# A change to a kernel

A Trainium2 kernel in Tile. Each change is traced through the code before it is run; then its result is given, and at the end why.

## The inputs

From the reference program:

~~~python
D_MODEL = 1024
BATCH = 1
SEQ = 256
DEPTH = 2
CHUNK = 64
Q_BLOCK = 128
HEAD_DIM = 64
D_MIX = D_MODEL
A_HEADS = 6
A_LEFT_CHUNKS = 8
A_REL_MAX = 128
A_NUM_REL = CHUNK + A_REL_MAX
B_HEADS = 5
IDX_HEADS = 8
IDX_DIM = 32
TOPK_MAX = 256
C_HEADS = 5
C_Q_RANK = 384
C_KV_RANK = 256
C_NOPE = 64
C_ROPE = 32
C_V = 64
D_FF = 2816
ROPE_THETA = 10000.0
EPS = 1e-6
NEG = -1e30
A_W = A_HEADS * HEAD_DIM
B_W = B_HEADS * HEAD_DIM
C_W = C_HEADS * C_V
IN_SIZES = (A_W, A_W, A_W, B_W, B_W, B_W, IDX_HEADS * IDX_DIM, IDX_DIM, IDX_HEADS,
            C_Q_RANK, C_KV_RANK, C_ROPE)
D_IN = 3 * A_W + 3 * B_W + IDX_HEADS * IDX_DIM + IDX_DIM + IDX_HEADS + C_Q_RANK + C_KV_RANK + C_ROPE
DEPTH_2 = 1
CTX_LEN = 256
GRID_W = 64
ML_WIDTH = D_MODEL // 2
ML_HEADS = 4
ML_HEAD_DIM = ML_WIDTH // ML_HEADS
ML_CHUNK = 128
GLA_WIDTH = D_MODEL - ML_WIDTH
GLA_HEADS = 4
GLA_DV = GLA_WIDTH // GLA_HEADS
GLA_KEY_WIDTH = GLA_WIDTH // 2
GLA_DK = GLA_KEY_WIDTH // GLA_HEADS
GLA_RANK = 16
def setup_inputs(seed=0):
    out = dict(first_inputs(seed))
    for name, value in second_inputs(seed + 1).items():
        if name != "x":
            out[name + "_2"] = value
    return out
def setup_inputs(seed=0):
    import zlib
    import numpy as np
    out = dict(_drawn_inputs(seed))
    spreads = {}
    factors = {'a_rel_bias': 3.405,
     'c_q_norm': 8.0,
     'c_kv_norm': 6.835,
     'ffn2_norm': 3.423,
     'b_mod_2': 2.813,
     'norm1_g_2': 7.836,
     'ml_norm_g_2': 64.0,
     'gla_alpha_b_2': 7.131,
     'gla_norm_g_2': 21.65,
     'norm2_g_2': 52.08,
     'norm_f_g_2': 8.463,
     'ml_conv_w_2': 6.406}
    for name, (base, spread) in spreads.items():
        noise = np.random.default_rng([zlib.crc32(name.encode()), seed]).standard_normal(out[name].shape)
        drawn = base * np.exp(spread * noise) if base else spread * noise
        out[name] = jnp.asarray(drawn.astype(out[name].dtype))
    for name, factor in factors.items():
        out[name] = (out[name] * factor).astype(out[name].dtype)
    return out
~~~

## The kernel

This version passes the check below. Parts that the changes do not touch are left out, as marked.

~~~python
from contextlib import ExitStack
import numpy as np
import concourse.bass as bass
import concourse.tile as tile
from concourse import mybir
F32 = mybir.dt.float32
F32R = mybir.dt.float32r
I32 = mybir.dt.int32
U32 = mybir.dt.uint32
U8 = mybir.dt.uint8
AF = mybir.ActivationFunctionType
OP = mybir.AluOpType
AX = mybir.AxisListType
D, T, FF = 1024, 256, 2816
KT, FT = D // 128, FF // 128
AH, BH, CH, IH = 6, 5, 5, 8
EPS = 1e-6
NEG = -1e30
LOW = -3e38
def tiles_of(w, cols):
    w = np.asarray(w)
    kt = w.shape[0] // 128
    w = np.concatenate([w, np.zeros((w.shape[0], 1), w.dtype)], axis=1).reshape(kt, 128, -1)
    return w[:, :, np.asarray(cols)].transpose(1, 2, 0, 3)
def span(a, n=128):
    return list(range(a, a + n))
def rows_of(w):
    w = np.asarray(w)
    return w.reshape(-1, 128, w.shape[1]).transpose(1, 0, 2)
def col_of(v):
    return np.asarray(v).reshape(-1, 128).T
OFF = {}
_o = 0
for _n, _s in (("aq", 384), ("ak", 384), ("av", 384), ("bq", 320), ("bk", 320), ("bv", 320), ("iq", 256),
               ("ik", 32), ("iw", 8), ("cq", 384), ("ckv", 256), ("kr", 32)):
    OFF[_n] = _o
    _o += _s
def win_tiles():
    o = OFF
    ik, kr = span(o["ik"], 32), span(o["kr"], 32)
    t0 = ik + ik + kr + ik
# ... lines 42 to 49 stand in the diff
    c, s = np.cos(ang).T, np.sin(ang).T
    n = 128 // d
    return (np.concatenate([c, c] * n, 0).astype(np.float32), np.concatenate([-s, s] * n, 0).astype(np.float32))
# ... lines 53 to 57 left out
def block1_arrays(i):
    f = lambda n: np.asarray(i[n])
    a = {}
    for n in ("ffn1", "ffn2"):
        g, u, d = f(n + "_w_gate"), f(n + "_w_up"), f(n + "_w_down")
        ff = [span(128 * j) for j in range(FT)]
        a[n + "_gu"] = np.stack([
            np.stack([tiles_of(g[l], ff), tiles_of(u[l], ff)], 2).transpose(1, 0, 2, 3, 4).reshape(FT, 128, 2048)
            for l in range(2)])
        a[n + "_d"] = np.stack([
            tiles_of(d[l], [span(128 * m) for m in range(KT)]).transpose(1, 0, 2, 3).reshape(KT, 128, 2, 1408)
            .transpose(0, 2, 1, 3).reshape(2 * KT, 128, 1408) for l in range(2)])
    w = f("w_in")
    wt = win_tiles()
    a["win"] = np.stack([
        np.concatenate([tiles_of(w[l], wt), np.zeros((128, 1, KT, 128), np.float32)], 1)
        .reshape(128, 10, 2048).transpose(1, 0, 2) for l in range(2)])
    av = np.stack([rows_of(w[l][:, OFF["av"]:OFF["av"] + 384]) for l in range(2)])
    bv = np.stack([rows_of(np.concatenate([w[l][:, OFF["bv"]:OFF["bv"] + 320], w[l][:, OFF["iw"]:OFF["iw"] + 8]], 1))
                   for l in range(2)])
    a["win_av"] = av.reshape(2, 128, 2, 4 * 384).transpose(0, 2, 1, 3)
    a["win_bv"] = bv.reshape(2, 128, 2, 4 * 328).transpose(0, 2, 1, 3)
    hq = []
    for h in range(CH):
        c = span(96 * h)
# ... lines 83 to 91 stand in the diff
    ok = np.concatenate([k[:, :128] // 64 <= q // 64, k // 64 <= (q + 128) // 64], 1)
    mask = np.where(ok, np.float32(0), np.float32(NEG)).astype(np.float32)
    rb = f("a_rel_bias")[:, :, np.clip(rel, -63, 128) + 63]
    a["abias"] = np.where(ok, rb, np.float32(NEG)).astype(np.float32).transpose(0, 2, 1, 3)
    a["xT"] = f("x")[0].T.reshape(KT, 128, T).transpose(1, 0, 2).reshape(128, KT * T)
    c64, s64 = rope_table(64)
# ... lines 98 to 107 stand in the diff
               ("gr", 512), ("glr", 32)):
    OFF2[_n] = _o
    _o += _s
# ... lines 111 to 118 left out
                g[32 * d + 16 + r] = glr + 16 * d + r
    return g
def block2_arrays(i):
# ... lines 122 to 128 stand in the diff
    tl += [t("gr", j) for j in range(4)] + [[-1] * 128]
    w = f("w_in")[0]
    a["win2"] = tiles_of(w, tl).reshape(128, 11, 2048).transpose(1, 0, 2)
    a["win2_v"] = np.stack([rows_of(w[:, o[n]:o[n] + 512]).reshape(128, 2, 2048).transpose(1, 0, 2) for n in ("mv", "gv")])
    a["wout2"] = tiles_of(f("w_out")[0], [span(128 * m) for m in range(KT)]).reshape(128, 4, 2048).transpose(1, 0, 2)
    a["wq"] = tiles_of(f("peer_wq")[0], [span(128 * m) for m in range(16)]).reshape(128, 8, 2048).transpose(1, 0, 2)
    a["keysT"] = f("peer_keys")[0].transpose(0, 3, 1, 2).reshape(8, 128, 256)
    a["ut"] = f("peer_u")[0].reshape(128, 64, 2, KT, 128).transpose(1, 4, 2, 3, 0).reshape(64, 128, 2048)
    a["vt"] = f("peer_v")[0].reshape(128, 64, 2048).transpose(1, 0, 2)
    a["ctxT"] = f("ctx")[0].T.reshape(KT, 128, T).transpose(1, 0, 2).reshape(128, KT * T)
# ... lines 139 to 141 left out
    gb = np.append(f("ml_gate_b")[0], np.float32(0))[gate_rows(0, None)].reshape(128, 1)
# ... lines 143 to 151 left out
    outer = [("ident", np.eye(128, dtype=np.float32)),
# ... lines 153 to 155 left out
    parts = [("lr", lr.reshape(128, 512)), ("gb", gb), ("ab", col_of(f("gla_alpha_b")[0])),
# ... lines 157 to 161 left out
class W:
    def __init__(self, k, src, cols, cut):
        self.cut, self.H, self.L = cut, [], []
        for o in range(0, cols, cut):
            n = min(cut, cols - o)
            raw = k.wp.tile([128, 1024], F32, name="raw", tag="raw", bufs=5)
            k.nc.sync.dma_start(raw[:, :n], src[:, o:o + n])
            H = k.wp.tile([128, 1024], F32R, name="wH", tag="wH", bufs=3)
# ... lines 170 to 174 left out
    def at(self, c, n=128):
        i, c = divmod(c, self.cut)
        return self.H[i][:, c:c + n], self.L[i][:, c:c + n]
class K:
# ... lines 179 to 181 left out
    def wchunk(self, src, cols, cut=None):
        return W(self, src, cols, cut or cols // 2)
    def mm3(self, out, w, c, x, k, first, last, skip=False):
        mm = self.nc.tensor.matmul
        (H, L), (xH, xL) = w.at(c), x
        mm(out, H, xH[:, k], start=first, stop=False, skip_group_check=skip)
        mm(out, H, xL[:, k], start=False, stop=False, skip_group_check=skip)
        mm(out, L, xH[:, k], start=False, stop=last, skip_group_check=skip)
    def mm3t(self, out, x, k, t, w, c, n, first, last, pick=lambda v: v):
        mm = self.nc.tensor.matmul
        (H, L), (xH, xL) = w.at(c, n), x
        s = slice(128 * t, 128 * t + 128)
        mm(out, xH[:, k, s], pick(H), start=first, stop=False)
# ... lines 195 to 207 stand in the diff
        a = self.sp.tile([128, n], F32, name="ra", tag="ra", bufs=2)
        v.tensor_scalar(a.bitcast(I32), m.bitcast(I32), 1, None, op0=OP.logical_shift_right)
        v.tensor_scalar(y.bitcast(I32), a.bitcast(I32), -1, 0x5f3759df, op0=OP.mult, op1=OP.add)
        for _ in range(3):
            v.tensor_tensor(a, y, y, op=OP.mult)
            v.scalar_tensor_tensor(a, a, -0.5, m, op0=OP.mult, op1=OP.mult)
# ... lines 214 to 239 stand in the diff
        H = pool.tile([128, kt, T], F32R, name=tag + "H", tag=tag + "H", bufs=1)
        L = pool.tile([128, kt, T], F32R, name=tag + "L", tag=tag + "L", bufs=1)
        for k in range(kt):
            nc.scalar.activation(H[:, k], x[:, k], AF.Copy, scale=g[:, k:k + 1])
            nc.vector.scalar_tensor_tensor(L[:, k], x[:, k], g[:, k:k + 1], H[:, k].bitcast(F32),
                                           op0=OP.mult, op1=OP.subtract)
        return H, L
    def c(self, name, a=None, b=None):
        for seg, t in self.consts:
            if name in seg:
                o, n = seg[name]
                return t[:, o + (a or 0):o + (n if b is None else b)]
    def load_consts(self, pool, i):
        ap = self.ap["cst%d" % i]
# ... lines 254 to 260 stand in the diff
        with self.tc.tile_pool(name="ffn", bufs=1) as fp:
            hH = fp.tile([128, FT, T], F32R, name="hH")
            hL = fp.tile([128, FT, T], F32R, name="hL")
            for j in range(FT):
                w = self.wchunk(self.ap[name + "_gu"][l, j], 2048)
                p = self.bank().rearrange("p (a t) -> p a t", a=2)
                for a in range(2):
                    for k in range(KT):
                        self.mm3(p[:, a], w, (a * KT + k) * 128, xs, k, k == 0, k == KT - 1)
                gu = fp.tile([128, 2, T], F32, name="gu", bufs=2)
                nc.vector.tensor_tensor(gu, p, rb[:, None, :].to_broadcast([128, 2, T]), op=OP.mult)
                s = fp.tile([128, T], F32, name="s", bufs=2)
                nc.scalar.activation(s, gu[:, 0], AF.Silu)
                h = fp.tile([128, T], F32, name="h", bufs=2)
# ... lines 275 to 280 stand in the diff
                    w = self.wchunk(self.ap[name + "_d"][l, 2 * m + half], 1408, 768)
                    for k in range(11):
                        self.mm3(p, w, k * 128, (hH, hL), 11 * half + k, half + k == 0, half * 11 + k == FT - 1)
                nc.vector.scalar_tensor_tensor(x[:, m], p, 0.5, x[:, m], op0=OP.mult, op1=OP.add)
    def rope(self, dst, src, n, tab, rows=slice(0, 128), split=None):
# ... lines 286 to 288 left out
        for a in range(0, n, 2):
            b = min(n, a + 2)
            p = self.bank("at").rearrange("p (a t) -> p a t", a=2)[rows, :b - a]
# ... lines 292 to 294 left out
            bc = lambda v: v[rows, None, :].to_broadcast([hi - lo, b - a, T])
            nc.vector.tensor_tensor(t1, src[rows, a:b], bc(co), op=OP.mult)
            nc.vector.tensor_tensor(t2, p, bc(si), op=OP.mult)
            if split is None:
                nc.vector.tensor_tensor(dst[rows, a:b], t1, t2, op=OP.add)
            else:
# ... lines 301 to 307 stand in the diff
        mx = self.kp.tile([128, 4], F32, name="mx", bufs=4)
        for t, c in ((0, slice(0, 128)), (1, slice(128, 384))):
            nc.vector.tensor_tensor_reduce(out=z[:, c], in0=s[:, c], in1=bias[:, c], scale=1.0, scalar=LOW,
                                           op0=OP.add, op1=OP.max, accum_out=mx[:, t:t + 1])
        nm = self.kp.tile([128, 2], F32, name="nm", bufs=4)
        nc.vector.tensor_scalar(nm, mx[:, :2], -scale, None, op0=OP.mult)
        e = self.kp.tile([128, 384], F32, name="e", bufs=3)
        sm = self.kp.tile([128, 2], F32, name="sm", bufs=4)
        for t, c in ((0, slice(0, 128)), (1, slice(128, 384))):
            nc.scalar.activation(e[:, c], z[:, c], AF.Exp, bias=nm[:, t:t + 1], scale=scale,
                                 accum_out=sm[:, t:t + 1])
        rs = self.kp.tile([128, 2], F32, name="rs", bufs=4)
# ... lines 320 to 326 stand in the diff
        nc.scalar.activation(et, pt[:, :384], AF.Copy)
        nc.tensor.matmul(o, v(0), et[:, :256], start=True, stop=False)
        nc.tensor.matmul(o[:, 128:], v(1), et[:, 256:], start=False, stop=True)
    def mixer(self, l):
        nc, x = self.nc, self.x
        xs = self.split_scaled(x, self.c("g_mix", KT * l, KT * l + KT), KT)
# ... lines 333 to 340 stand in the diff
            for a in range(n):
                for k in range(KT):
                    self.mm3(p[:, a], w, (a * KT + k) * 128, xs, k, k == 0, k == KT - 1)
            return p
        def mul(out, p):
            nc.vector.tensor_tensor(out, p, rb[:, None, :].to_broadcast([128, out.shape[1], T]), op=OP.mult)
        ix = kp.tile([128, 3, T], F32, name="ix")
        cq = kp.tile([128, 3, T], F32, name="cq")
        ckv = kp.tile([128, 2, T], F32, name="ckv")
        bq = kp.tile([128, 2, T], F32, name="bq")
        bk = kp.tile([128, 2, T], F32, name="bk")
        b4 = kp.tile([128, 1, T], F32, name="b4")
        mul(ix[:, 0:2], pair(0))
        p = pair(1)
# ... lines 355 to 358 left out
        kr = kp.tile([128, T], F32, name="kr")
        nc.vector.tensor_copy(kr[64:96], ixr[64:96, 0])
        nc.vector.tensor_copy(ixr[64:96, 0], ixr[32:64, 0])
        def tokmajor(src, n, outw):
            ps = [self.bank() for _ in range(2)]
            for c in range(2):
                w = self.wchunk(self.ap[src][l, c], 4 * n)
                for k in range(4):
                    for t in range(2):
                        self.mm3t(ps[t][:, :n], xs, 4 * c + k, t, w, k * n, n, c + k == 0, c * 4 + k == KT - 1)
            for t in range(2):
                nc.scalar.activation(outw[:, t], ps[t][:, :n], AF.Copy, scale=rc[:, t:t + 1])
        bv = kp.tile([128, 2, 328], F32, name="bv")
# ... lines 372 to 374 left out
        sc = kp.tile([128, 384], F32, name="sc")
        for h in range(IH):
            r = slice(32 * (h % 4), 32 * (h % 4) + 32)
            d = self.bank("at")
# ... lines 379 to 382 left out
            nc.scalar.activation(rl, d[:, :384], AF.Relu, scale=32 ** -0.5)
            for t, c in ((0, slice(0, 128)), (1, slice(128, 384))):
                nc.vector.scalar_tensor_tensor(sc[:, c], rl[:, c], iw[:, t, h:h + 1],
                                               self.c("mask")[:, c] if h == 0 else sc[:, c],
                                               op0=OP.mult, op1=OP.add)
        p = pair(2)
        mul(cq[:, 1:3], p)
# ... lines 390 to 406 stand in the diff
        bkr = kp.tile([128, 2, T], F32, name="bkr")
        self.rope(bqr, bq, 2, "64")
        self.rope(bkr, bk, 2, "64")
        ak = kp.tile([128, 3, T], F32, name="ak")
        aq = kp.tile([128, 3, T], F32, name="aq")
        p = pair(6)
        mul(b4, p[:, 0:1])
        mul(ak[:, 0:1], p[:, 1:2])
        q4 = kp.tile([64, T], F32, name="q4")
        k4 = kp.tile([64, T], F32, name="k4")
        def put(a, t1, t2):
            nc.vector.tensor_tensor(q4, t1[0:64, 0], t2[0:64, 0], op=OP.add)
            nc.vector.tensor_tensor(k4, t1[64:128, 0], t2[64:128, 0], op=OP.add)
        self.rope(None, b4, 1, "64", split=put)
        wq = self.wchunk(self.ap["uq"][l], 1920, 1024)
        wk = self.wchunk(self.ap["ukv"][l], 1280)
        qc = kp.tile([128, CH, T], F32, name="qc")
        kc = kp.tile([128, CH, T], F32, name="kc")
        for h in range(CH):
            p = self.bank().rearrange("p (a t) -> p a t", a=2)
            for k in range(3):
                self.mm3(p[:, 0], wq, (h * 3 + k) * 128, qs, k, k == 0, k == 2)
            for k in range(2):
                self.mm3(p[:, 1], wk, k * 640 + h * 128, ks, k, k == 0, k == 1)
            nc.vector.tensor_tensor(qc[:96, h], p[:96, 0], rq[:96], op=OP.mult)
            nc.vector.tensor_tensor(kc[:64, h], p[:64, 1], rk[:64], op=OP.mult)
            nc.gpsimd.tensor_copy(kc[64:96, h], kr[64:96])
        vc = kp.tile([128, 2, 320], F32, name="vc")
        for t in range(2):
            p = self.bank()
            for k in range(2):
                self.mm3t(p[:, :320], ks, k, t, wk, k * 640, 640, k == 0, k == 1,
# ... lines 439 to 498 stand in the diff
        a = self.sp.tile([128, KT], F32, name="mA", tag="mA", bufs=2)
        nc.vector.scalar_tensor_tensor(a, sc, 1.0, g, op0=OP.add, op1=OP.mult)
        H = self.bp.tile([128, KT, T], F32R, name="xH", tag="xH", bufs=1)
        L = self.bp.tile([128, KT, T], F32R, name="xL", tag="xL", bufs=1)
        for k in range(KT):
            t = self.kp.tile([128, T], F32, name="mt", tag="mt", bufs=2)
            nc.vector.scalar_tensor_tensor(t, x[:, k], a[:, k:k + 1], rb, op0=OP.mult, op1=OP.mult)
            if dst is None:
                nc.scalar.activation(H[:, k], t, AF.Identity, bias=sh[:, k:k + 1])
                nc.vector.scalar_tensor_tensor(L[:, k], t, sh[:, k:k + 1], H[:, k].bitcast(F32), op0=OP.add,
                                               op1=OP.subtract)
            else:
                nc.scalar.activation(dst[:, k], t, AF.Identity, bias=sh[:, k:k + 1])
                nc.scalar.activation(H[:, k], dst[:, k], AF.Copy)
# ... lines 513 to 525 left out
        nc.scalar.activation(y, p, AF.Copy, scale=cw(1))
# ... lines 527 to 540 left out
        nc.scalar.activation(e, e, AF.Exp, scale=-1.0)
        nc.scalar.activation(e, e, AF.Ln, bias=1.0)
        nc.vector.tensor_tensor(dst, dst, e, op=OP.subtract)
    def side(self, xs, lat):
        nc, kp = self.nc, self.kp
        s = {}
        G = kp.tile([128, T], F32, name="G")
# ... lines 548 to 571 left out
        be = kp.tile([64, 2], F32, name="be")
# ... lines 573 to 576 left out
        ms, Ms = [], []
# ... lines 578 to 592 left out
        at = lambda d, j: (slice(32 * d, 32 * d + 32), slice(128 * (j ^ d), 128 * (j ^ d) + 128))
# ... lines 594 to 605 left out
        ab = kp.tile([128, 2, 64], F32, name="abc")
# ... lines 607 to 665 left out
        for n in range(2):
            ps = [self.bank() for _ in range(2)]
# ... lines 668 to 689 left out
        kt = kp.tile([128, 2, 4, 128], F32, name="kt", tag="C4")
# ... lines 691 to 735 left out
        for a in range(2):
            qs = [self.bank("at").rearrange("p (d c e) -> p d c e", d=2, c=2) for _ in range(2)]
            order = [[(3 - c if d else c) for c in range(4)] for d in range(2)]
# ... lines 739 to 747 left out
            for d in range(2):
                q = lambda c: qs[c % 2][:, d, c // 2]
                if lat:
                    nc.scalar.activation(SS[:, a, d, order[d][0]], self.S[a, d], AF.Copy)
                    for n in range(3):
                        c = order[d][n]
                        nc.vector.scalar_tensor_tensor(SS[:, a, d, order[d][n + 1]], SS[:, a, d, c],
                                                       eb[:, d, a, c:c + 1], q(c), op0=OP.mult, op1=OP.add)
                else:
                    S = self.g2.tile([128, 128], F32, name="S%d%d" % (a, d))
                    self.S[a, d] = S
                    nc.vector.tensor_copy(S, q(order[d][0]))
                    for c in order[d][1:]:
                        nc.vector.scalar_tensor_tensor(S, S, eb[:, d, a, c:c + 1], q(c), op0=OP.mult, op1=OP.add)
# ... lines 762 to 764 left out
    def norm_heads(self, h, dst, g, gate):
        nc, kp = self.nc, self.kp
        ss = kp.tile([128, 2, 4], F32, name="hss", bufs=2)
        for t in range(2):
# ... lines 769 to 775 stand in the diff
                nc.vector.tensor_scalar(h[:, t, n], h[:, t, n], r[:, 4 * t + n:4 * t + n + 1], None, op0=OP.mult)
        for n in range(4):
            q = self.bank("at")
            for t in range(2):
                nc.tensor.transpose(q[:, 128 * t:128 * t + 128], h[:, t, n], self.ident)
            y = kp.tile([128, T], F32, name="hy", bufs=2)
            nc.vector.scalar_tensor_tensor(y, q[:, :T], g[:, n:n + 1], gate[:, n], op0=OP.mult, op1=OP.mult)
            nc.scalar.activation(H[:, n], y, AF.Copy)
            nc.vector.tensor_tensor(L[:, n], y, H[:, n].bitcast(F32), op=OP.subtract)
    def mlstm_out(self, s, dst):
        nc, kp = self.nc, self.kp
# ... lines 787 to 789 left out
        for h in range(4):
# ... lines 791 to 795 left out
            for d in range(2):
# ... lines 797 to 804 left out
                sc = kp.tile([128, 2, 128], F32, name="msc", bufs=3)
# ... lines 806 to 834 left out
        nc, kp = self.nc, self.kp
# ... lines 836 to 893 left out
    def peer(self, dbg):
# ... lines 895 to 899 left out
        with ExitStack() as es:
# ... lines 901 to 903 left out
            G = []
# ... lines 905 to 920 left out
            with tc.tile_pool(name="route", bufs=1) as kp:
# ... lines 922 to 939 left out
                    s = kp.tile([128, 2, 2, 128], F32, name="ps", bufs=2)
# ... lines 941 to 962 left out
            G.append(op2.tile([128, 128 - N0, T], F32, name="G"))
# ... lines 964 to 992 left out
            acc = []
# ... lines 994 to 1012 left out
        with tc.tile_pool(name="end", bufs=1) as kp:
# ... lines 1014 to 1020 left out
            rb, _ = self.stats(x, KT, D)
# ... lines 1022 to 1024 left out
    def choose(self, kp, s, best, ij, i16):
# ... lines 1026 to 1042 left out
        for a in range(2):
            oh = kp.tile([128, 16, 16], F32, name="oh", bufs=2)
            v.tensor_tensor(oh, hlf[:, a, :, None].to_broadcast([128, 16, 16]),
                            i16[:, None, :].to_broadcast([128, 16, 16]), op=OP.is_equal)
            v.tensor_tensor(oh, oh, f16[:, a, None, :].to_broadcast([128, 16, 16]), op=OP.mult)
            v.tensor_reduce(out=ij[a], in_=oh, op=OP.add, axis=AX.X)
    def latents(self, dbg):
        tc, nc, x = self.tc, self.nc, self.x
        g = lambda j: self.mod[:, 8 * j:8 * j + 8, 0]
        gc = lambda j: self.mod[:, 8 * j:8 * j + 8, 1]
        rb, _ = self.stats(x, KT, D)
        for k in range(KT):
            nc.vector.scalar_tensor_tensor(x[:, k], x[:, k], self.c("g_fin", k, k + 1), rb, op0=OP.mult, op1=OP.mult)
        self.C = []
# ... lines 1057 to 1063 stand in the diff
            self.side(xs, False)
        with tc.tile_pool(name="lat", bufs=1) as self.kp:
            xs = self.modnorm(x, self.c("g1"), g(1), g(0))
            s = self.side(xs, True)
            oH = self.bp.tile([128, KT, T], F32R, name="xH", tag="xH", bufs=1)
            oL = self.bp.tile([128, KT, T], F32R, name="xL", tag="xL", bufs=1)
            self.mlstm_out(s, (oH, oL))
            self.gla_out(s, (oH, oL))
            for c in range(4):
                p = self.pair2(self.ap["wout2"][c], (oH, oL))
                for a in range(2):
                    k = 2 * c + a
                    nc.vector.scalar_tensor_tensor(x[:, k], p[:, a], g(2)[:, k:k + 1], x[:, k], op0=OP.mult, op1=OP.add)
        if dbg: nc.sync.dma_start(dbg[6], x)
        nc.sync.dma_start(self.xd, x)
        with tc.tile_pool(name="h2", bufs=1) as self.kp:
            self.h2 = self.modnorm(x, self.c("g2"), g(4), g(3))
    def run(self, dbg, part=None):
        tc, nc = self.tc, self.nc
        with ExitStack() as es:
            self.sp = es.enter_context(tc.tile_pool(name="s", bufs=1))
# ... lines 1085 to 1117 stand in the diff
        seg[n] = (o, v.shape[1])
# ... lines 1119 to 1129 stand in the diff
def kernel(**inputs):
    import concourse.bacc as bacc
    from concourse.bass_utils import run_bass_kernel_spmd
    arrays, segs = all_arrays(inputs)
    nc = bacc.Bacc("TRN2", target_bir_lowering=False, num_devices=1)
    ap = {n: nc.dram_tensor(n, v.shape, mybir.dt.from_np(v.dtype), kind="ExternalInput").ap() for n, v in arrays.items()}
# ... lines 1136 to 1139 left out
    y = r.results[0]["out"].reshape(128, KT, T).transpose(2, 1, 0).reshape(1, T, D)
    return np.ascontiguousarray(y)
~~~

## The check

Each version is built for the chip and then run in the instruction-level simulator with its race detector on. The run must end, and the outputs must be finite and agree with the reference within bounds. A version can fail by a data race, a semaphore race, a deadlock, NaN or inf, wrong values, a read of memory that it has not written, or a refusal by the build. The simulator fills memory that was never written with NaN and refuses most reads of bytes that still belong to an earlier tile. Tile gives a tile its slot at its first write; tiles of one tag take their slots in the order in which the code first writes them, while other ready work may be reordered; a deadlock over slots is found when the kernel is built.

## Change 1, to the kernel above

~~~diff
--- before.py
+++ after.py
@@ -42,8 +42,8 @@
     b4 = span(o["bq"] + 256, 64) + span(o["bk"] + 256, 64)
     return [t0, span(o["iq"]), span(o["iq"] + 128), span(o["cq"]), span(o["cq"] + 128), span(o["cq"] + 256),
             span(o["ckv"]), span(o["ckv"] + 128), span(o["bq"]), span(o["bq"] + 128), span(o["bk"]),
-            span(o["bk"] + 128), b4, span(o["ak"]), span(o["ak"] + 128), span(o["ak"] + 256),
-            span(o["aq"]), span(o["aq"] + 128), span(o["aq"] + 256)]
+            span(o["bk"] + 128), b4, span(o["ak"]), span(o["aq"]), span(o["ak"] + 128), span(o["aq"] + 128),
+            span(o["ak"] + 256), span(o["aq"] + 256)]
 def rope_table(d):
     inv = np.float32(10000.0) ** (-np.arange(0, d, 2, dtype=np.float32) / np.float32(d))
     ang = np.arange(T, dtype=np.float32)[:, None] * inv.astype(np.float32)[None, :]
@@ -83,9 +83,12 @@
         hq.append([v if v < 480 else -1 for v in c])
     a["uq"] = np.stack([tiles_of(f("c_w_uq")[l], hq).reshape(128, 1920) for l in range(2)])
     a["ukv"] = np.stack([rows_of(f("c_w_ukv")[l]).reshape(128, 1280) for l in range(2)])
-    a["wout"] = np.stack([
-        tiles_of(f("w_out")[l], [span(128 * m) for m in range(KT)]).reshape(128, 4, 2048).transpose(1, 0, 2)
-        for l in range(2)])
+    wo = []
+    for l in range(2):
+        t = tiles_of(f("w_out")[l], [span(128 * m) for m in range(KT)])
+        wo.append(np.concatenate([t[:, :6, 3:].reshape(128, -1), t[:, :6, :3].reshape(128, -1),
+                                  t[:, 6:, 3:].reshape(128, -1), t[:, 6:, :3].reshape(128, -1)], 1))
+    a["wout"] = np.stack(wo)
     q = np.arange(128)[:, None]
     k = np.arange(256)[None, :]
     rel = np.concatenate([q - k[:, :128], q + 128 - k], 1)
@@ -98,10 +101,10 @@
     c32, s32 = rope_table(32)
     parts = [("cos64", c64), ("sin64", s64), ("cos32", c32), ("sin32", s32), ("sw64", swap_matrix(64)),
              ("sw32", swap_matrix(32)), ("mask", mask),
-             ("g_ffn1", col_of(f("ffn1_norm"))), ("g_mix", col_of(f("mix_norm"))),
-             ("g_ffn2", col_of(f("ffn2_norm"))), ("g_cq", col_of(f("c_q_norm"))),
-             ("g_ckv", col_of(f("c_kv_norm"))), ("g_fin", col_of(f("final_norm")))]
-    return a, parts
+             ("g_cq", col_of(f("c_q_norm"))), ("g_ckv", col_of(f("c_kv_norm")))]
+    gains = [("g_ffn1", col_of(f("ffn1_norm"))), ("g_mix", col_of(f("mix_norm"))),
+             ("g_ffn2", col_of(f("ffn2_norm"))), ("g_fin", col_of(f("final_norm")))]
+    return a, gains, parts
 OFF2 = {}
 _o = 0
 for _n, _s in (("mq", 512), ("mk", 512), ("mv", 512), ("mo", 512), ("mg", 16), ("gq", 256), ("gk", 256), ("gv", 512),
@@ -122,7 +125,7 @@
     f = lambda n: np.asarray(i[n + "_2"])
     o = OFF2
     a = {}
-    a["wmod"] = (rows_of(f("w_mod")[0]).reshape(128, 4, 2, 12, 512).transpose(3, 1, 0, 2, 4).reshape(12, 4, 128, 1024))
+    a["wmod"] = f("w_mod")[0].reshape(KT, 128, 6 * D)
     t = lambda n, j: span(o[n] + 128 * j)
     tl = [gate_rows(o["mg"], o["glr"]), t("gk", 0), t("gk", 1)] + [t("mk", j) for j in range(4)]
     tl += [t("gq", 0), t("gq", 1)] + [t("mq", j) for j in range(4)] + [t("mo", j) for j in range(4)]
@@ -195,13 +198,7 @@
         mm(out, xH[:, k, s], pick(L), start=False, stop=False)
         mm(out, xL[:, k, s], pick(H), start=False, stop=last)
     def bank(self, name="mm"):
-        return self.ps.tile([128, 512], F32, name=name, tag=name, bufs=4)
-    def rsqrt(self, ss, n, dim):
-        nc = self.nc
-        v = nc.vector
-        m = self.sp.tile([128, n], F32, name="rm", tag="rm", bufs=2)
-        v.tensor_scalar(m, ss, 1.0 / dim, EPS, op0=OP.mult, op1=OP.add)
-        return self.rsqrt_of(m, n)
+        return self.ps.tile([128, 512], F32, name=name, tag=name, bufs=self.banks[name])
     def rsqrt_of(self, m, n):
         v = self.nc.vector
         y = self.sp.tile([128, n], F32, name="ry", tag="ry", bufs=2)
@@ -214,26 +211,36 @@
             v.scalar_tensor_tensor(y, a, 1.5, y, op0=OP.add, op1=OP.mult)
         return y
     def stats(self, x, kt, dim, tag="rb"):
+        return self.stats_many(((x, kt, dim, tag),))[0]
+    def stats_many(self, items):
         nc = self.nc
-        sq = self.qp.tile([128, KT, T], F32, name="sq", tag="sq", bufs=1)
-        nc.scalar.activation(sq[:, :kt], x[:, :kt], AF.Square)
-        n = kt
-        while n > 1:
-            h = n // 2
-            nc.vector.tensor_tensor(sq[:, :h], sq[:, :h], sq[:, n - h:n], op=OP.add)
-            n -= h
-        p = self.bank("at")
-        for t in range(2):
-            nc.tensor.matmul(p[:, t:t + 1], sq[:, 0, 128 * t:128 * t + 128], self.ones[:, :1], start=True, stop=True)
-        r = self.rsqrt(p[:, :2], 2, dim)
-        rc = self.sp.tile([128, 2], F32, name=tag + "c", tag=tag + "c", bufs=1)
-        nc.vector.tensor_copy(rc, r)
-        q = self.bank("at")
-        for t in range(2):
-            nc.tensor.transpose(q[:, 128 * t:128 * t + 128], rc[:, t:t + 1].to_broadcast([128, 128]), self.ident)
-        rb = (self.bp if tag == "rb" else self.kp).tile([128, T], F32, name=tag, tag=tag, bufs=1)
-        nc.scalar.activation(rb, q[:, :T], AF.Copy)
-        return rb, rc
+        n = len(items)
+        m = self.sp.tile([128, 2 * n], F32, name="rm", tag="rm", bufs=2)
+        for i, (x, kt, dim, tag) in enumerate(items):
+            sq = self.qp.tile([128, KT, T], F32, name="sq", tag="sq", bufs=1)
+            for a in range(0, kt, 2):
+                b = min(kt, a + 2)
+                nc.scalar.activation(sq[:, a:b], x[:, a:b], AF.Square)
+                if a:
+                    nc.vector.tensor_tensor(sq[:, :b - a], sq[:, :b - a], sq[:, a:b], op=OP.add)
+            nc.vector.tensor_tensor(sq[:, 0], sq[:, 0], sq[:, 1], op=OP.add)
+            p = self.bank("at")
+            for t in range(2):
+                nc.tensor.matmul(p[:, t:t + 1], sq[:, 0, 128 * t:128 * t + 128], self.ones[:, :1], start=True, stop=True)
+            nc.vector.tensor_scalar(m[:, 2 * i:2 * i + 2], p[:, :2], 1.0 / dim, EPS, op0=OP.mult, op1=OP.add)
+        r = self.rsqrt_of(m, 2 * n)
+        out = []
+        for i, (x, kt, dim, tag) in enumerate(items):
+            pool = self.bp if tag == "rb" else self.kp
+            rc = pool.tile([128, 2], F32, name=tag + "c", tag=tag + "c", bufs=1)
+            nc.vector.tensor_copy(rc, r[:, 2 * i:2 * i + 2])
+            q = self.bank("at")
+            for t in range(2):
+                nc.tensor.transpose(q[:, 128 * t:128 * t + 128], rc[:, t:t + 1].to_broadcast([128, 128]), self.ident)
+            rb = pool.tile([128, T], F32, name=tag, tag=tag, bufs=1)
+            nc.scalar.activation(rb, q[:, :T], AF.Copy)
+            out.append((rb, rc))
+        return out
     def split_scaled(self, x, g, kt, tag="x"):
         nc = self.nc
         pool = self.bp if tag == "x" else self.kp
@@ -254,7 +261,7 @@
         t = pool.tile([128, ap.shape[1]], F32, name="cst%d" % i)
         self.nc.sync.dma_start(t, ap)
         self.consts.append((self.segs[i], t))
-    def ffn(self, name, l):
+    def ffn(self, name, l, side=iter(())):
         nc, x = self.nc, self.x
         xs = self.split_scaled(x, self.c("g_" + name, KT * l, KT * l + KT), KT)
         rb, _ = self.stats(x, KT, D)
@@ -275,6 +282,7 @@
                 nc.vector.tensor_tensor(h, s, gu[:, 1], op=OP.mult)
                 nc.scalar.activation(hH[:, j], h, AF.Copy)
                 nc.vector.tensor_tensor(hL[:, j], h, hH[:, j].bitcast(F32), op=OP.subtract)
+                next(side, None)
             for m in range(KT):
                 p = self.bank()[:, :T]
                 for half in range(2):
@@ -301,7 +309,7 @@
                 split(a, t1, t2)
     def head(self, q, k, bias, scale, v, o):
         nc = self.nc
-        s = self.bank()
+        s = self.bank("s")
         nc.tensor.matmul(s[:, :128], q[:, :128], k[:, :128], start=True, stop=True)
         nc.tensor.matmul(s[:, 128:384], q[:, 128:], k, start=True, stop=True)
         z = self.kp.tile([128, 384], F32, name="z", bufs=2)
@@ -320,7 +328,7 @@
         nc.vector.reciprocal(rs, sm)
         for t, c in ((0, slice(0, 128)), (1, slice(128, 384))):
             nc.vector.tensor_scalar(e[:, c], e[:, c], rs[:, t:t + 1], None, op0=OP.mult)
-        pt = self.bank("at")
+        pt = self.bank("pt")
         for a in range(3):
             nc.tensor.transpose(pt[:, 128 * a:128 * a + 128], e[:, 128 * a:128 * a + 128], self.ident)
         et = self.kp.tile([128, 384], F32, name="et", bufs=3)
@@ -333,8 +341,6 @@
         rb, rc = self.stats(x, KT, D)
         kp = self.kp
         bc2 = rb[:, None, :].to_broadcast([128, 2, T])
-        ab = kp.tile([128, AH, 384], F32, name="ab")
-        nc.sync.dma_start(ab, self.ap["abias"][l])
         def pair(c, n=2):
             w = self.wchunk(self.ap["win"][l, c][:, :1024 * n], 1024 * n)
             p = self.bank().rearrange("p (a t) -> p a t", a=2)
@@ -390,17 +396,10 @@
         p = pair(3)
         mul(ckv, p)
         qs = self.split_scaled(cq, self.c("g_cq", 3 * l, 3 * l + 3), 3, "cq")
-        rq, _ = self.stats(cq, 3, 384, "rq")
         ks = self.split_scaled(ckv, self.c("g_ckv", 2 * l, 2 * l + 2), 2, "ck")
-        rk, rkc = self.stats(ckv, 2, 256, "rk")
-        m8 = kp.tile([128, 8], F32, name="m8", bufs=4)
-        for c in (slice(0, 128), slice(128, 384)):
-            for r in range(8):
-                m8 = kp.tile([128, 8], F32, name="m8", bufs=4)
-                nc.vector.max(out=m8, in_=sc[:, c])
-                nc.vector.match_replace(out=sc[:, c], in_to_replace=m8, in_values=sc[:, c], imm_value=LOW)
-        bm = kp.tile([128, 384], F32, name="bm")
-        nc.vector.tensor_scalar(bm, sc, LOW, NEG, op0=OP.not_equal, op1=OP.mult)
+        (rq, _), (rk, rkc) = self.stats_many(((cq, 3, 384, "rq"), (ckv, 2, 256, "rk")))
+        ab = kp.tile([128, AH, 384], F32, name="ab")
+        nc.sync.dma_start(ab, self.ap["abias"][l])
         mul(bq, pair(4))
         mul(bk, pair(5))
         bqr = kp.tile([128, 2, T], F32, name="bqr")
@@ -439,60 +438,88 @@
                           lambda v: v.rearrange("p (h e) -> p h e", h=CH)[:, :, 64:])
             nc.scalar.activation(vc[:, t], p[:, :320], AF.Copy, scale=rkc[:, t:t + 1])
         self.rope(qc, qc, CH, "32", rows=slice(64, 96))
-        av = kp.tile([128, 2, 384], F32, name="av")
-        tokmajor("win_av", 384, av)
-        mul(ak[:, 1:3], pair(7))
-        p = pair(8)
-        nc.vector.scalar_tensor_tensor(aq[:, 0:2], p, 0.125, rb[:, None, :].to_broadcast([128, 2, T]),
-                                       op0=OP.mult, op1=OP.mult)
-        p = pair(9, 1)
-        nc.vector.scalar_tensor_tensor(aq[:, 2], p[:, 0], 0.125, rb, op0=OP.mult, op1=OP.mult)
+        for c in (slice(0, 128), slice(128, 384)):
+            for r in range(8):
+                m8 = kp.tile([128, 8], F32, name="m8", bufs=4)
+                nc.vector.max(out=m8, in_=sc[:, c])
+                nc.vector.match_replace(out=sc[:, c], in_to_replace=m8, in_values=sc[:, c], imm_value=LOW)
+        bm = kp.tile([128, 384], F32, name="bm")
+        nc.vector.tensor_scalar(bm, sc, LOW, NEG, op0=OP.not_equal, op1=OP.mult)
         oH = kp.tile([128, KT, T], F32R, name="oH")
         oL = kp.tile([128, KT, T], F32R, name="oL")
-        heads = []
-        for h in range(AH):
-            r = slice(64 * (h % 2), 64 * (h % 2) + 64)
-            heads.append((aq[r, h // 2], ak[r, h // 2], ab[:, h], 1.0,
-                          lambda t, h=h: av[:, t, 64 * h:64 * h + 64]))
+        out = {}
+        def attend(h, q, k, bias, scale, v):
+            m = h // 2
+            if m not in out:
+                out[m] = self.bank("o")[:, :T]
+            o = out[m]
+            self.head(q, k, bias, scale, v, o[64 * (h % 2):64 * (h % 2) + 64])
+            out[m, h % 2] = True
+            if (m, 1 - h % 2) in out:
+                nc.scalar.activation(oH[:, m], o, AF.Copy)
+                nc.vector.tensor_tensor(oL[:, m], o, oH[:, m].bitcast(F32), op=OP.subtract)
+        for h in (1, 2, 3, 4):
+            attend(11 + h, qc[:96, h], kc[:96, h], self.c("mask"), 96 ** -0.5,
+                   lambda t, h=h: vc[:, t, 64 * h:64 * h + 64])
         for h in range(BH):
             r = slice(64 * (h % 2), 64 * (h % 2) + 64)
             q, k = (bqr[r, h // 2], bkr[r, h // 2]) if h < 4 else (q4, k4)
-            heads.append((q, k, bm, 0.125, lambda t, h=h: bv[:, t, 64 * h:64 * h + 64]))
-        for h in range(CH):
-            heads.append((qc[:96, h], kc[:96, h], self.c("mask"), 96 ** -0.5,
-                          lambda t, h=h: vc[:, t, 64 * h:64 * h + 64]))
-        for m in (3, 4, 5, 6, 7, 0, 1, 2):
-            o = self.bank("at")[:, :T]
-            for s in range(2):
-                q, k, bias, scale, v = heads[2 * m + s]
-                self.head(q, k, bias, scale, v, o[64 * s:64 * s + 64])
-            nc.scalar.activation(oH[:, m], o, AF.Copy)
-            nc.vector.tensor_tensor(oL[:, m], o, oH[:, m].bitcast(F32), op=OP.subtract)
-        order = (3, 4, 5, 6, 7, 0, 1, 2)
-        for c in range(4):
-            w = self.wchunk(self.ap["wout"][l, c], 2048)
-            p = self.bank().rearrange("p (a t) -> p a t", a=2)
-            for a in range(2):
-                for n, k in enumerate(order):
-                    self.mm3(p[:, a], w, (a * KT + k) * 128, (oH, oL), k, n == 0, n == KT - 1)
-            nc.vector.tensor_tensor(x[:, 2 * c:2 * c + 2], p, x[:, 2 * c:2 * c + 2], op=OP.add)
-    def modulation(self, n0, n1):
+            attend(6 + h, q, k, bm, 0.125, lambda t, h=h: bv[:, t, 64 * h:64 * h + 64])
+        attend(11, qc[:96, 0], kc[:96, 0], self.c("mask"), 96 ** -0.5, lambda t: vc[:, t, :64])
+        av = kp.tile([128, 2, 384], F32, name="av")
+        tokmajor("win_av", 384, av)
+        def qkA(j, p):
+            nc.vector.scalar_tensor_tensor(aq[:, j], p, 0.125, rb, op0=OP.mult, op1=OP.mult)
+        def headsA(j):
+            for h in (2 * j, 2 * j + 1):
+                r = slice(64 * (h % 2), 64 * (h % 2) + 64)
+                attend(h, aq[r, j], ak[r, j], ab[:, h], 1.0, lambda t: av[:, t, 64 * h:64 * h + 64])
+        p = pair(7)
+        qkA(0, p[:, 0])
+        mul(ak[:, 1:2], p[:, 1:2])
+        headsA(0)
+        p = pair(8)
+        qkA(1, p[:, 0])
+        mul(ak[:, 2:3], p[:, 1:2])
+        headsA(1)
+        qkA(2, pair(9, 1)[:, 0])
+        headsA(2)
+        w = self.wchunk(self.ap["wout"][l], 8192, 1024)
+        at = 0
+        for ms, ks in (((0, 1, 2, 3, 4, 5), (3, 4, 5, 6, 7)), ((0, 1, 2, 3, 4, 5), (0, 1, 2)),
+                       ((6, 7), (3, 4, 5, 6, 7)), ((6, 7), (0, 1, 2))):
+            for m in ms:
+                if m % 2 == 0 and 3 in ks:
+                    out["w", m // 2] = self.bank("mm" if m < 4 else "at").rearrange("p (a t) -> p a t", a=2)
+                p = out["w", m // 2]
+                for k in ks:
+                    self.mm3(p[:, m % 2], w, at, (oH, oL), k, k == 3 and m % 2 == 0, k == 2, skip=True)
+                    at += 128
+                if 0 in ks:
+                    nc.vector.tensor_tensor(x[:, m], p[:, m % 2], x[:, m], op=OP.add)
+    def modulation(self, pool):
         nc = self.nc
-        for n in range(n0, n1):
-            p = self.bank()
-            for h in range(4):
+        for n in range(6):
+            sides = 2 if n < 2 else 1
+            acc = [pool.tile([128, D], F32, name="macc%d" % i) for i in range(sides)]
+            for k in range(KT):
                 raw = self.wp.tile([128, 1024], F32, name="raw", tag="raw", bufs=5)
-                nc.sync.dma_start(raw, self.ap["wmod"][n, h])
-                for k in range(2):
-                    nc.tensor.matmul(p[:2], self.cv[:, 2 * h + k], raw[:, 512 * k:512 * k + 512], start=h + k == 0,
-                                     stop=2 * h + k == 7)
-            row = self.kp.tile([2, 512], F32, name="mrow", tag="mrow", bufs=1)
-            nc.scalar.activation(row, p[:2], AF.Copy)
+                nc.sync.dma_start(raw, self.ap["wmod"][k, :, D * n:D * n + D])
+                for i in range(sides):
+                    if k == 0:
+                        nc.vector.tensor_scalar(acc[i], raw, self.cv[:, k, i:i + 1], None, op0=OP.mult)
+                    else:
+                        nc.vector.scalar_tensor_tensor(acc[i], raw, self.cv[:, k, i:i + 1], acc[i], op0=OP.mult,
+                                                       op1=OP.add)
+                yield
             q = self.bank("at")
-            for j in range(4):
-                nc.tensor.transpose(q[:, 2 * j:2 * j + 2], row[:, 128 * j:128 * j + 128], self.ident[:2, :2])
-            nc.vector.tensor_tensor(self.mod[:, 4 * n:4 * n + 4], q[:, :8].rearrange("p (j c) -> p j c", c=2),
-                                    self.c("bmod", 4 * n, 4 * n + 4)[:, :, None].to_broadcast([128, 4, 2]), op=OP.add)
+            for i in range(sides):
+                for j in range(KT):
+                    nc.tensor.matmul(q[:, KT * i + j:KT * i + j + 1], acc[i][:, 128 * j:128 * j + 128],
+                                     self.ones[:, :1], start=True, stop=True)
+            for i in range(sides):
+                nc.vector.tensor_tensor(self.mod[:, KT * n:KT * n + KT, i], q[:, KT * i:KT * i + KT],
+                                        self.c("bmod", KT * n, KT * n + KT), op=OP.add)
     def modnorm(self, x, g, sc, sh, dst=None):
         nc = self.nc
         rb, _ = self.stats(x, KT, D)
@@ -769,7 +796,9 @@
             for n in range(4):
                 sq = kp.tile([128, 128], F32, name="hsq", bufs=2)
                 nc.scalar.activation(sq, h[:, t, n], AF.Square, accum_out=ss[:, t, n:n + 1])
-        r = self.rsqrt(ss.rearrange("p t h -> p (t h)"), 8, 128)
+        m = kp.tile([128, 8], F32, name="hm8", bufs=2)
+        nc.vector.tensor_scalar(m, ss.rearrange("p t h -> p (t h)"), 1.0 / 128, EPS, op0=OP.mult, op1=OP.add)
+        r = self.rsqrt_of(m, 8)
         H, L = dst
         for t in range(2):
             for n in range(4):
@@ -1057,7 +1086,6 @@
         self.nid = self.g2.tile([64, 64], F32, name="nid")
         nc.vector.tensor_scalar(self.nid, self.ident[:64, :64], -1.0, None, op0=OP.mult)
         with tc.tile_pool(name="ctx", bufs=1) as self.kp:
-            self.modulation(0, 12)
             cx = self.kp.tile([128, KT, T], F32, name="cx")
             nc.sync.dma_start(cx, self.ap["ctxT"])
             xs = self.modnorm(cx, self.c("g1"), gc(1), gc(0))
@@ -1085,33 +1113,42 @@
             self.bp = es.enter_context(tc.tile_pool(name="b", bufs=1))
             self.wp = es.enter_context(tc.tile_pool(name="w", bufs=1))
             dp = es.enter_context(tc.tile_pool(name="d", bufs=1, space=bass.MemoryType.DRAM))
-            self.ps = es.enter_context(tc.tile_pool(name="ps", bufs=1, space=bass.MemoryType.PSUM))
             self.xd = dp.tile([128, KT, T], F32, name="xd")
             self.ones = self.sp.tile([128, 128], F32, name="ones")
             nc.vector.memset(self.ones, 1.0)
             with tc.tile_pool(name="g", bufs=1) as gp, tc.tile_pool(name="q", bufs=1) as self.qp:
                 self.x = gp.tile([128, KT, T], F32, name="x")
-                nc.sync.dma_start(self.x, self.ap["xT"])
-                self.load_consts(gp, 1)
                 self.load_consts(self.sp, 0)
+                for k in range(0, KT, 2):
+                    nc.sync.dma_start(self.x[:, k:k + 2], self.ap["xT"][:, T * k:T * k + 2 * T])
                 self.ident = self.c("ident")
                 self.cv = gp.tile([128, KT, 2], F32, name="cvs")
                 nc.scalar.activation(self.cv, self.c("cv").rearrange("p (k c) -> p k c", c=2), AF.Silu)
                 self.mod = self.sp.tile([128, 48, 2], F32, name="mod")
-                for l in range(2 if part != 2 else 0):
-                    self.ffn("ffn1", l)
-                    if dbg: nc.sync.dma_start(dbg[3 * l], self.x)
-                    with tc.tile_pool(name="mix", bufs=1) as self.kp:
-                        self.mixer(l)
-                    if dbg: nc.sync.dma_start(dbg[3 * l + 1], self.x)
-                    self.ffn("ffn2", l)
-                    if dbg: nc.sync.dma_start(dbg[3 * l + 2], self.x)
+                side = self.modulation(gp)
+                self.banks = {"mm": 2, "at": 2, "s": 2, "pt": 1, "o": 1}
+                with tc.tile_pool(name="ps", bufs=1, space=bass.MemoryType.PSUM) as self.ps:
+                    for l in range(2 if part != 2 else 0):
+                        self.ffn("ffn1", l, side)
+                        if dbg: nc.sync.dma_start(dbg[3 * l], self.x)
+                        if l == 0:
+                            self.load_consts(gp, 1)
+                        with tc.tile_pool(name="mix", bufs=1) as self.kp:
+                            self.mixer(l)
+                        if dbg: nc.sync.dma_start(dbg[3 * l + 1], self.x)
+                        self.ffn("ffn2", l, side)
+                        if dbg: nc.sync.dma_start(dbg[3 * l + 2], self.x)
+                    for _ in side:
+                        pass
                 if part == 1:
                     return
-                with tc.tile_pool(name="g2", bufs=1) as self.g2:
+                self.banks = {"mm": 4, "at": 4}
+                with tc.tile_pool(name="g2", bufs=1) as self.g2, \
+                        tc.tile_pool(name="ps1", bufs=1, space=bass.MemoryType.PSUM) as self.ps:
                     self.load_consts(self.g2, 2)
                     self.latents(dbg)
-            self.peer(dbg)
+            with tc.tile_pool(name="ps2", bufs=1, space=bass.MemoryType.PSUM) as self.ps:
+                self.peer(dbg)
 def pack(parts):
     seg, o = {}, 0
     for n, v in parts:
@@ -1119,11 +1156,11 @@
         o += v.shape[1]
     return np.concatenate([np.asarray(v) for _, v in parts], axis=1), seg
 def all_arrays(i):
-    a, one = block1_arrays(i)
+    a, gains, one = block1_arrays(i)
     b, outer, two = block2_arrays(i)
     a.update(b)
     segs = []
-    for n, parts in enumerate((outer, one, two)):
+    for n, parts in enumerate((gains + outer, one, two)):
         a["cst%d" % n], seg = pack(parts)
         segs.append(seg)
     return {k: np.ascontiguousarray(v) for k, v in a.items()}, segs
~~~

### Trace

1. The diff, in order.
   - `win_tiles`: column tiles reordered to ak0, aq0, ak1, aq1, ak2, aq2.
   - `wout`: one [128, 8192] array per layer in four pieces.
   - Constants: the g_ffn1, g_mix, g_ffn2 and g_fin gains move into segment 0.
   - `wmod`: now [8, 128, 6144].
   - `bank`: bufs comes from `self.banks[name]`, formerly 4 for each tag; `rsqrt` goes.
   - `stats_many`: a shared `rm` tile, with rc moved to bp/kp.
   - `ffn`: takes a side generator. `head`: tags "s" and "pt".
   - `mixer`: `ab` loads later, top-k moves later, heads go through `attend`, and the output projection is rewritten.
   - `modulation`: vector accumulation into macc tiles.
   - `norm_heads`: own `hm8` tile.
   - `run`: three PSUM pools; banks mm 2, at 2, s 2, pt 1, o 1, later mm 4, at 4.

2. Weight columns. Tile 12 is b4, 13 ak0, 14 aq0, 15 ak1, 16 aq1, 17 ak2, 18 aq2. `pair(6)` gives b4 and ak0; `pair(7)` gives aq0 and ak1; `pair(8)` gives aq1 and ak2; `pair(9, 1)` gives aq2. The calls `qkA(0, p[:, 0])`, `mul(ak[:, 1:2], p[:, 1:2])` and so on match. Closed.

3. `wout` order. Piece one is m 0..5 with k 3..7, 30 tiles; piece two m 0..5 with k 0..2, 18; then 10 and 6. The sum is 64 tiles, 8192 columns. The loop steps `at` by 128 in the same order, and a cut of 1024 never splits a tile. Closed.

4. Does the output bank lose a partial sum? `k == 3 and m % 2 == 0` sets first_mm only on the first matmul of each bank. The odd m then finds its 256 columns' bits clear and overwrites; the second pass adds. The Trainium skill's PSUM page gives this as a working idiom for disjoint columns. Live banks are two "mm" and at most two "at", within the counts. Closed.

5. Does `wchunk(self.ap["wout"][l], 8192, 1024)` stall, making eight wH tiles over three slots before any matmul is written? Chunk 0's eight tiles serve m=0 k 3..7 and m=1 k 3..5. They need no later chunk, so those matmuls run, release slot 0, and chunk 3 follows. The three banks of the first pass are all available. Closed.

6. `stats_many`: for kt=3 the trips are a=0..2, then a=2..3, adding into sq[:, :1]; then sq[:, 0] += sq[:, 1]. For kt=2 the loop has one trip and then the same add. Every byte of m (2n columns) is written before `rsqrt_of`. Closed.

7. `attend`: the order is 12, 13 (m=6), 14, 15 (m=7), 6, 7, 8, 9, 10, 11 (m=3, 4, 5), then 0..5. Each "o" tile gets both halves before the next is opened, so one slot serves. The lambda in `headsA` captures h but is called at once inside `head`. Closed.

8. `modulation`: 48 yields against 22 calls of `next` per ffn, four ffns, then a drain. The read of `self.c("bmod", ...)` now occurs during ffn1, when only segment 0 is loaded; the line placing "bmod" is left out, so nothing is concluded from it.

9. PSUM total: 2+2+2+1+1 = 8 banks of 2 KiB, exactly the eight that exist. The later pools have 4+4, opened after the first closes. Space closes, but the "mm" tag fell from 4 to 2, so every place holding several "mm" tiles needs walking. `tokmajor` holds two, and its chunks go in order; it fits.

10. Now the unchanged uq/ukv loop. `wq = self.wchunk(self.ap["uq"][l], 1920, 1024)` makes two wH tiles: wq0 (tiles 0..7) and wq1 (tiles 8..14). `wk = self.wchunk(self.ap["ukv"][l], 1280)` cuts at 640: wk0 and wk1. That is four tiles of tag "wH", and `bufs=3`. First writes go in code order, so wq0, wq1 and wk0 take the three slots, and wk1 waits for one of them.

11. Which releases first? wq0's last reader is tile 7, index h*3+k with h=2, k=1. wq1 is read from tile 8 (h=2, k=2) to h=4. wk0 serves k=0 of every head up to h=4, since the column is k*640 + h*128. The earliest release is therefore wq0, after h=2, k=1.

12. Can h=2 be reached? Each head takes `p = self.bank()...`, tag "mm". Head 0's tile is read by the qc and kc products, and kc needs `p[:, 1]`, whose k=1 matmul reads column 640 + 0, that is wk1. So head 0's bank cannot be released before wk1 is written. Head 1's bank is the same: its k=1 matmul reads wk1.

13. With the former four banks, heads 0, 1 and 2 could each hold one. PE work not needing wk1 went ahead, head 2's tiles 6 and 7 ran, wq0 was released, and wk1 was loaded. That resolves how three wH slots sufficed before.

14. With two banks, head 0 and head 1 hold both. Head 2's first matmul needs a third. The cycle is: wk1's write waits for wq0's release; that waits for head 2's k=0 and k=1 matmuls; those wait for an "mm" slot; that waits for head 0's kc read; that waits for wk1.

15. Does any reordering break it? Same-tag first writes are ordered, so head 2 cannot precede head 0's bank and wk1 cannot precede wk0. Other tags ("at", "s", "pt", "o") cannot serve an "mm" tile. Nothing in the left-out lines 170-174 changes `bufs=3` on wH. The cycle holds on every schedule, in layer 0.

16. Remaining new operands: `modulation` uses matmuls of acc against ones into "at" columns of one element each, each with start and stop and no accumulation over several, so cleared bits lose nothing. `norm_heads` writes m fully before use. Nothing worse appears.

17. Weighing: the slot cycle between "wH" (3) and "mm" (2) in the uq/ukv loop is certain and found when the kernel is built. The unseen "bmod" placement remains only an unknown. The forecast is a deadlock over slots.

Verdict before the run: it deadlocks (chance of passing: 5 in 100).

### Result

The version deadlocked.

~~~text
DeadlockException: Deadlock detected!
Tile wH_3286 (needed by I-3288, InstActivation from kernel.py::174) is waiting for a slot of tag 'wH' (without tag= or offset=, a tile's tag is its name) of pool 'w' (bufs=3); all of that tag's slots are held by wH_3268, wH_3274, wH_3280.
Tile mm_3330 (needed by I-3331, InstMatmult from kernel.py::190) is waiting for a slot of tag 'mm' (without tag= or offset=, a tile's tag is its name) of pool 'ps' (bufs=2); all of that tag's slots are held by mm_3292, mm_3311.
Tile raw_3819 (needed by I-3820, InstDMACopy from kernel.py::171) is waiting for a slot of tag 'raw' (without tag= or offset=, a tile's tag is its name) of pool 'w' (bufs=5); all of that tag's slots are held by raw_3284, raw_3745, raw_3751, raw_3781, raw_3787.
If the tiles on a line above must be live at the same time, raise bufs= for their tag or give some of them another tag.
  line 1174, in kernel: with tile.TileContext(nc) as tc:
~~~

## Trying a fix

Step 14 found this cycle: `wH_3286` is wk1, barred by wq0, wq1 and wk0 (`wH_3268`, `wH_3274`, `wH_3280`); `mm_3330` is head 2's bank, barred by `mm_3292` and `mm_3311`. Loading `wk` first leaves only wq1 waiting, without needing a third bank.

~~~diff
--- before.py
+++ after.py
@@ -418,6 +418,6 @@
             nc.vector.tensor_tensor(k4, t1[64:128, 0], t2[64:128, 0], op=OP.add)
         self.rope(None, b4, 1, "64", split=put)
+        wk = self.wchunk(self.ap["ukv"][l], 1280)
         wq = self.wchunk(self.ap["uq"][l], 1920, 1024)
-        wk = self.wchunk(self.ap["ukv"][l], 1280)
         qc = kp.tile([128, CH, T], F32, name="qc")
         kc = kp.tile([128, CH, T], F32, name="kc")
~~~

wk0, wk1 and wq0 take the three slots, so heads 0 and 1 finish and free their banks. Head 2's k=0 and k=1 products then end wq0's use, and wq1 loads for its k=2. No tile or byte is added. The other printed uses of two "mm" banks need no third. What the deadlock may have hidden is SBUF space or values resting on left-out lines; passing is likely. Chance of passing: 83 in 100.

The patched version passed the check.

The pass confirms that the order `wk` then `wq` cures the fault for the check; the patched version was not run on a chip. The order alone changes, and no count or part of the change is given up. The wait moves from wk1 to the second `wq` chunk, which can no longer be written before head 2's k=1 products.

## Why change 1 failed

The deciding rule is the one stated under The check: tiles of one tag are first written in the order in which the code writes them. So wk1 cannot take a slot ahead of wq1 or wk0, and the head that would free the oldest chunk must get a bank first. The former `bufs=4` for "mm" gave head 2 that bank.

On a chip. The build stops while the instructions are being ordered, so no program exists and nothing reaches a chip.

The trace in hindsight. Steps 10 to 14 decided the case and hold: they count the slots and banks and find the cycle that the build reports. Step 13 also named what had protected the loop. The trace did not foresee the "raw" line, which is likely a consequence, since a raw tile cannot be released before the "wH" write that reads it.

Step 8 left the place of "bmod" open. The patched version keeps the `modulation` lines unchanged and passes, which settles that doubt. No second fault appeared.

To carry over. When a change cuts the bufs of a tag, walk each loop, changed or not, that opens a tile of that tag per trip and reads tiles of another tag that exceed their own slots: check that a trip which releases one of those tiles can get its own slot before the waiting tile is written.
